# A change to a kernel

A Trainium2 kernel in Tile for eight cores. Each change is traced through the code before it is run; then its result is given, and at the end why.

## The inputs

From the reference program:

~~~python
D_MODEL = 1024
BATCH = 1
SEQ = 256
DEPTH = 1
MOBA_HEADS = 8
MOBA_HEAD_DIM = 64
MOBA_WIDTH = MOBA_HEADS * MOBA_HEAD_DIM
MOBA_BLOCK = 256
MOBA_TOPK = 3
MOBA_Q_CHUNK = 16
ROPE_THETA = 10000.0
GLA_HEADS = 4
GLA_DK = D_MODEL // 4
GLA_DV = D_MODEL // 2
GLA_HEAD_K = GLA_DK // GLA_HEADS
GLA_HEAD_V = GLA_DV // GLA_HEADS
GLA_GATE_RANK = 16
GLA_GATE_NORM = 16.0
GLA_CHUNK = 64
N_BRANCH = 2
RMS_EPS = 1e-6
NEG_INF = -1e30
IN_SPLITS = (
    MOBA_WIDTH, MOBA_WIDTH, MOBA_WIDTH, MOBA_WIDTH,
    GLA_DK, GLA_DK, GLA_DV, GLA_DV,
    GLA_GATE_RANK,
    D_MODEL, D_MODEL,
)
N_IN = sum(IN_SPLITS)
kernel_name = "hybrid_moba_gla_gated_merge"
_drawn_inputs = setup_float32
def setup_float32(seed: int = 0) -> dict:
    key = jax.random.key(0)
    ks = jax.random.split(key, 11)
    nrm = jax.random.normal
    return {
        "x": nrm(ks[0], (BATCH, SEQ, D_MODEL), jnp.float32),
        "norm_in_g": 1.0 + 0.01 * nrm(ks[1], (DEPTH, D_MODEL), jnp.float32),
        "w_in": nrm(ks[2], (DEPTH, D_MODEL, N_IN), jnp.float32) * D_MODEL ** -0.5,
        "b_merge": 0.01 * nrm(ks[3], (DEPTH, N_BRANCH, D_MODEL), jnp.float32),
        "w_gla_fg2": nrm(ks[4], (DEPTH, GLA_GATE_RANK, GLA_DK), jnp.float32) * GLA_GATE_RANK ** -0.5,
        "b_gla_fg": 0.1 * nrm(ks[5], (DEPTH, GLA_DK), jnp.float32),
        "gla_norm_g": 1.0 + 0.01 * nrm(ks[6], (DEPTH, GLA_HEAD_V), jnp.float32),
        "w_proj_a": nrm(ks[7], (DEPTH, MOBA_WIDTH, D_MODEL), jnp.float32) * MOBA_WIDTH ** -0.5,
        "w_proj_b": nrm(ks[8], (DEPTH, GLA_DV, D_MODEL), jnp.float32) * GLA_DV ** -0.5,
        "w_out": nrm(ks[9], (DEPTH, D_MODEL, D_MODEL), jnp.float32) * D_MODEL ** -0.5,
        "norm_f_g": 1.0 + 0.01 * nrm(ks[10], (D_MODEL,), jnp.float32),
    }
def setup_float32(seed=0):
    import zlib
    import numpy as np
    out = dict(_drawn_inputs(seed))
    spreads = {}
    factors = {'norm_in_g': 8.0,
     'b_merge': 43.487,
     'b_gla_fg': 4.095,
     'gla_norm_g': 60.027,
     'norm_f_g': 34.052}
    for name, (base, spread) in spreads.items():
        noise = np.random.default_rng([zlib.crc32(name.encode()), seed]).standard_normal(out[name].shape)
        drawn = base * np.exp(spread * noise) if base else spread * noise
        out[name] = __import__('jax').numpy.asarray(drawn.astype(out[name].dtype))
    for name, factor in factors.items():
        out[name] = (out[name] * factor).astype(out[name].dtype)
    return out
def setup_inputs():
    return {k: jnp.asarray(v).astype(jnp.bfloat16) for k, v in setup_float32(0).items()}
~~~

## The kernel

This version passes the check below.

~~~python
import ml_dtypes
import numpy as np
import concourse.bass as bass
from concourse import mybir
F32 = mybir.dt.float32
BF = mybir.dt.bfloat16
U16 = mybir.dt.uint16
ACT = mybir.ActivationFunctionType
ALU = mybir.AluOpType
AX = mybir.AxisListType
GROUPS = [list(range(8))]
COLS8 = ("core_a", "core_b", "hbm")
HEAD4 = ("core_a", "core_b")
EMAX = 2.0**115
def input_shard_spec():
    return {
        "w_proj_a": (None, None, COLS8),
        "w_proj_b": (None, None, COLS8),
        "w_out": (None, None, COLS8),
        "b_merge": (None, None, COLS8),
        "w_gla_fg2": (None, None, HEAD4),
        "b_gla_fg": (None, HEAD4),
        "gla_norm_g": (None, "hbm"),
        "norm_f_g": (COLS8,),
    }
def _rope_tables():
    half = 32
    inv = 1.0 / (10000.0 ** (np.arange(half, dtype=np.float64) / half))
    ang = np.arange(256, dtype=np.float64)[None, :] * inv[:, None]
    cos, sin = np.cos(ang), np.sin(ang)
    c = np.concatenate([cos, cos], 0)
    s = np.concatenate([sin, -sin], 0)
    tab = np.stack([np.concatenate([c * 0.125, c], 0), np.concatenate([s * 0.125, s], 0)], 1)
    return tab.astype(ml_dtypes.bfloat16)
def _sum_tables():
    s = np.arange(128)[:, None]
    t = np.arange(128)[None, :]
    upto = lambda e: (s <= e).astype(np.float64)
    leaf = upto(t) - upto(t // 32 * 32 + 15)
    j64, j32 = np.arange(64)[None, :], np.arange(64)[None, :]
    n, j = j32 // 32, j32 % 32
    q = [upto(64 + j64) - upto(63), upto(64 * n + 32 + j) - upto(64 * n + 31), upto(t)]
    k = [upto(63) - upto(j64), upto(64 * n + 31) - upto(64 * n + j), upto(127) - upto(t)]
    q[0], k[0] = np.broadcast_to(q[0], (128, 64)), np.broadcast_to(k[0], (128, 64))
    return np.concatenate([leaf, *q, -leaf, *k], 1).astype(ml_dtypes.bfloat16)
def kernel(tc, ins, outs):
    nc = tc.nc
    x, out = ins["x"][0], outs[0][0]
    rope = nc.inline_tensor(_rope_tables(), name="rope_tab")
    sums = nc.inline_tensor(_sum_tables(), name="sum_tab")
    W = ins["w_in"][0].rearrange("(p k) n -> p k n", k=8)
    V, A, G, PE, SP = nc.vector, nc.scalar, nc.gpsimd, nc.tensor, nc.sync
    mm = PE.matmul
    with (
        tc.sbuf_pool(name="sb", bufs=1) as sb,
        tc.psum_pool(name="ps", bufs=8) as pp,
        tc.manual_schedule(),
    ):
        def ps(shape, dt=F32):
            return pp.tile(shape, dt, tag="ps", name="pst")
        def T(shape, dt, name):
            return sb.tile(shape, dt, name=name)
        OAB = T([128, 8, 256], BF, "OAB")
        M = T([128, 8, 256], BF, "M")
        F = T([128, 8, 260], U16, "F")
        xt = [T([128, 1024], BF, f"xt{i}") for i in range(2)]
        g_in = T([128, 8], BF, "g_in")
        w_gf = T([128, 8, 32], BF, "w_gf")
        w_gqk = T([128, 8, 128], BF, "w_gqk")
        w_mqk = T([128, 8, 128], BF, "w_mqk")
        w_gv = T([128, 8, 128], BF, "w_gv")
        w_mv = T([128, 8, 64], BF, "w_mv")
        w_gate = T([128, 8, 128], BF, "w_gate")
        w_ga = T([128, 8, 128], BF, "w_ga")
        w_gb = T([128, 8, 128], BF, "w_gb")
        rt = T([128, 2, 256], BF, "rt")
        cst = T([128, 2, 384], BF, "cst")
        wpab = T([128, 8, 128], BF, "wpab")
        wo = T([128, 8, 128], BF, "wo")
        xres = T([128, 2, 128], BF, "xres")
        wfg = T([128, 64], BF, "wfg")
        bfg = T([128, 64], BF, "bfg")
        gng = T([128, 1], BF, "gng")
        bm = T([128, 2], BF, "bm")
        gf = T([128, 128], BF, "gf")
        SP.dma_start(out=xt[0][:], in_=x[0:128, :])
        A.dma_start(out=g_in[:], in_=ins["norm_in_g"][0].rearrange("(p k) -> p k", k=8))
        A.dma_start(out=xt[1][:], in_=x[128:256, :])
        A.preload_act_table_set("natural_log_exp_and_others")
        pid = SP.partition_id()
        par = pid % 2
        head = pid // 2
        SP.dma_start(out=w_gf[:, :, 0:16], in_=W[:, :, 3584:3600])
        def wload(tile, specs):
            at = 0
            for off, n in specs:
                SP.dma_start(out=tile[:, :, at : at + n], in_=W[:, :, bass.ds(off, n)])
                at += n
        wload(w_gqk, [(head * 64 + 2048, 64), (head * 64 + 2304, 64)])
        wload(w_mqk, [(pid * 64, 64), (pid * 64 + 512, 64)])
        SP.dma_start(out=cst[:], in_=sums[:, :].rearrange("p (a c) -> p a c", a=2))
        SP.dma_start(out=rt[:], in_=rope[:, :, :])
        wload(w_gate, [(pid * 64 + 1536, 64), (pid * 64 + 3072, 64)])
        wload(w_gv, [(pid * 64 + 2560, 64), (head * 128 + 64 - par * 64 + 2560, 64)])
        wload(w_mv, [(pid * 64 + 1024, 64)])
        wload(w_ga, [(pid * 128 + 3600, 128)])
        wload(w_gb, [(pid * 128 + 4624, 128)])
        SP.dma_start(out=wpab[0:64], in_=ins["w_proj_a"][0].rearrange("(k p) n -> p k n", p=64))
        SP.dma_start(out=wpab[64:128], in_=ins["w_proj_b"][0].rearrange("(k p) n -> p k n", p=64))
        SP.dma_start(out=xres[:], in_=x.rearrange("(a p) d -> p a d", p=128)[:, :, bass.ds(pid * 128, 128)])
        ones = T([128, 128], BF, "ones")
        ident = T([128, 128], BF, "ident")
        onesf = T([128, 128], F32, "onesf")
        perm = T([128, 128], BF, "perm")
        tri = T([128, 128], BF, "tri")
        msk = T([128, 128], U16, "msk")
        zero = T([128, 512], BF, "zero")
        V.memset(zero[:], 0.0)
        V.memset(wfg[:], 0.0)
        V.memset(w_gf[:, :, 16:32], 0.0)
        G.memset(ones[:], 1.0)
        G.affine_select(out=ident[:], in_=ones[:], pattern=[[-1, 128]], compare_op=ALU.is_equal, fill=0.0, base=0, channel_multiplier=1)
        for g in range(4):
            G.dma_start(out=wfg[32 * g : 32 * g + 16, :], in_=ins["w_gla_fg2"][0])
        V.memset(onesf[:], 1.0)
        epsb = T([128, 1], F32, "epsb")
        V.memset(epsb[:], 1e-6)
        eps64 = T([128, 1], F32, "eps64")
        V.memset(eps64[:], 64e-6)
        qb_ = T([64, 256], BF, "qb_")
        kb_ = T([64, 256], BF, "kb_")
        V.memset(qb_[:], 0.0)
        V.memset(kb_[:], 0.0)
        Ab = T([128, 3, 128], BF, "Ab")
        V.memset(Ab[:], 0.0)
        def warm(n, w=512):
            t = ps([128, w])
            for _ in range(n):
                mm(t[:], zero[:, 0:128], zero[:, 0:w], start=True, stop=True, skip_group_check=True)
        warm(5)
        pv = perm[:].rearrange("p (b h i) -> p b h i", b=2, h=2)
        iv = ident[:].rearrange("p (b h i) -> p b h i", b=2, h=2)
        G.tensor_copy(pv[:, :, 0, :], iv[:, :, 1, :])
        G.tensor_copy(pv[:, :, 1, :], iv[:, :, 0, :])
        G.dma_start(out=bfg[:], in_=ins["b_gla_fg"][0].partition_broadcast(128))
        G.affine_select(out=tri[:], in_=zero[:, 0:128], pattern=[[-1, 128]], compare_op=ALU.is_ge, fill=-1e30, base=0, channel_multiplier=1)
        G.affine_select(out=msk[:].bitcast(BF), in_=ones[:], pattern=[[1, 128]], compare_op=ALU.is_ge, fill=0.0, base=0, channel_multiplier=-1)
        with tc.collective(replica_groups=GROUPS, shared_outs=[OAB[:], M[:], F[:]], sems=4) as cc:
            s1, s2, s3, s4 = cc.sems
            hT = T([128, 8, 256], BF, "hT")
            G8 = T([128, 8, 128], BF, "G8")
            ssq = T([128, 4], F32, "ssq")
            rstd = T([128, 2], F32, "rstd")
            lnx = T([128, 2], F32, "lnx")
            junk = T([128, 1024], BF, "junk")
            junk2 = T([128, 512], BF, "junk2")
            R = T([128, 256], F32, "R")
            dg = T([128, 2, 128], F32, "dg")
            rb = ps([128, 256])
            gfp = ps([128, 256])
            V.tensor_copy(G8[:], g_in[:].unsqueeze(2).to_broadcast([128, 8, 128]))
            tps = []
            for i in range(2):
                tp = ps([128, 8, 128], BF)
                xv = xt[i][:].rearrange("t (p k) -> t k p", k=8)
                for k in range(8):
                    PE.transpose(tp[:, k, :], xv[:, k, :], ident[:])
                tps.append(tp)
            A.activation(junk[:], xt[0][:], ACT.Square, accum_out=ssq[:, 0:1])
            A.activation(junk[:, 0:512], xt[1][:, 0:512], ACT.Square, accum_out=ssq[:, 1:2])
            V.scalar_tensor_tensor(junk2[:], xt[1][:, 512:1024], 1.0, xt[1][:, 512:1024], ALU.mult, ALU.mult, accum_out=ssq[:, 2:3])
            V.tensor_scalar(ssq[:, 3:4], ssq[:, 2:3], 1.0 / 1024, 1e-6, ALU.mult, ALU.add)
            V.tensor_tensor(hT[:, :, 0:128], tps[0][:], G8[:], ALU.mult)
            V.tensor_tensor(hT[:, :, 128:256], tps[1][:], G8[:], ALU.mult)
            A.activation(lnx[:, 0:1], ssq[:, 0:1], ACT.Ln, bias=epsb[:], scale=1.0 / 1024)
            A.activation(lnx[:, 1:2], ssq[:, 1:2], ACT.Ln, bias=ssq[:, 3:4], scale=1.0 / 1024)
            A.activation(rstd[:], lnx[:], ACT.Exp, scale=-0.5)
            A.mul(dg[:, 0, :], ident[:], rstd[:, 0:1])
            G.tensor_scalar(dg[:, 1, :], ident[:], rstd[:, 1:2], None, ALU.mult)
            gfT = T([128, 256], BF, "gfT")
            for i in range(2):
                tk = slice(128 * i, 128 * i + 128)
                for k in range(2):
                    for g in range(4):
                        mm(gfp[32 * g : 32 * g + 32, tk], w_gf[:, 2 * g + k, :], hT[:, 2 * g + k, tk], start=(k == 0), stop=(k == 1), tile_position=(0, 32 * g), skip_group_check=True)
            A.copy(gfT[:], gfp[:])
            for i in range(2):
                mm(rb[:, 128 * i : 128 * i + 128], onesf[:], dg[:, i, :], start=True, stop=True)
            A.copy(R[:], rb[:])
            def projT(w, n, *between):
                t = ps([n, 256])
                for k in range(8):
                    mm(t[:], w[:, k, :], hT[:, k, :], start=(k == 0), stop=(k == 7))
                    if k == 3 and between:
                        between[0]()
                return t
            def projN(w, n, evac):
                for i in range(2):
                    t = ps([128, n])
                    for k in range(8):
                        mm(t[:], hT[:, k, 128 * i : 128 * i + 128], w[:, k, :], start=(k == 0), stop=(k == 7))
                    evac(i, t)
            gngf = T([128, 1], F32, "gngf")
            nbm = T([128, 2], F32, "nbm")
            zp = [ps([128, 64]) for _ in range(2)]
            def zmm():
                for i in range(2):
                    mm(zp[i][:], gfT[:, 128 * i : 128 * i + 128], wfg[:], start=True, stop=True)
            gqkp = projT(w_gqk, 128, zmm)
            z = T([128, 2, 64], F32, "z")
            za = T([128, 2, 64], F32, "za")
            L = T([128, 2, 64], BF, "L")
            for i in range(2):
                V.scalar_tensor_tensor(z[:, i], zp[i][:], rstd[:, i : i + 1], bfg[:], ALU.mult, ALU.add)
            A.activation(za[:], z[:], ACT.Abs)
            V.tensor_scalar(z[:], z[:], 0.0, None, ALU.min)
            A.activation(za[:], za[:], ACT.Exp, scale=-1.0)
            A.activation(za[:], za[:], ACT.Ln, bias=1.0)
            gqk = T([128, 256], BF, "gqk")
            V.tensor_tensor(L[:], z[:], za[:], ALU.subtract)
            V.tensor_tensor(gqk[:], gqkp[:], R[:], ALU.mult)
            mqkp = projT(w_mqk, 128)
            mqk = T([128, 256], BF, "mqk")
            A.copy(mqk[:], mqkp[:])
            RT = T([128, 2, 256], BF, "RT")
            t12 = T([128, 2, 256], BF, "t12")
            G.tensor_tensor(RT[:], rt[:], R[:].unsqueeze(1).to_broadcast([128, 2, 256]), ALU.mult)
            G.dma_start(out=gng[64:128, :], in_=ins["gla_norm_g"][0].rearrange("(p o) -> p o", o=1))
            G.dma_start(out=bm[:], in_=ins["b_merge"][0].rearrange("b p -> p b"))
            G.dma_start(out=gf[:], in_=ins["norm_f_g"][:].partition_broadcast(128))
            G.tensor_copy(gngf[64:128, :], gng[64:128, :])
            G.tensor_scalar(nbm[:], bm[:], -1.0, None, ALU.mult)
            El = T([128, 256], BF, "El")
            Ev = T([128, 384], BF, "Ev")
            Dl = ps([128, 256])
            Dv = ps([128, 384])
            sides = [slice(0, 64), slice(64, 128)]
            for i in range(2):
                for a, pr in enumerate(sides):
                    mm(Dl[pr, 128 * i : 128 * i + 128], L[:, i], cst[:, a, 0:128], start=True, stop=True)
            A.activation(El[:], Dl[:], ACT.Exp, scale=1.0 / 16)
            for i in range(2):
                for a, pr in enumerate(sides):
                    o = Dv[pr, 0:256].rearrange("p (l t w) -> p t l w", l=2, t=2)[:, i]
                    mm(o, L[:, i], cst[:, a, 128:256], start=True, stop=True)
            for a, pr in enumerate(sides):
                mm(Dv[pr, 256:384], L[:, 1 - a], cst[:, a, 256:384], start=True, stop=True)
            A.activation(Ev[:], Dv[:], ACT.Exp, scale=1.0 / 16)
            V.tensor_tensor(t12[:], mqk[:].unsqueeze(1).to_broadcast([128, 2, 256]), RT[:], ALU.mult)
            qkp = [ps([64, 256]) for _ in range(2)]
            qkr = [T([64, 256], BF, f"qkr{s}") for s in range(2)]
            def rotary():
                for a, pr in enumerate(sides):
                    mm(qkp[a][:], ident[:, pr], t12[:, 0, :], start=True, stop=False)
                    mm(qkp[a][:], perm[:, pr], t12[:, 1, :], start=False, stop=True)
            gtp = projT(w_gate, 128, rotary)
            zg = T([128, 256], F32, "zg")
            eg = T([128, 256], F32, "eg")
            Gt = T([128, 256], F32, "Gt")
            for a in range(2):
                A.copy(qkr[a][:], qkp[a][:])
            qr, kr = qkr
            ql = T([64, 256], BF, "ql")
            kl = T([64, 256], BF, "kl")
            qa_ = T([64, 128], BF, "qa_")
            ka_ = T([64, 128], BF, "ka_")
            qc_ = T([64, 128], BF, "qc_")
            kc_ = T([64, 128], BF, "kc_")
            def v4(ap, w, side):
                return ap.rearrange("p (n h w) -> p n h w", h=2, w=w)[:, :, side, :]
            def v3(ap, w):
                return ap.rearrange("p (n w) -> p n w", w=w)
            V.tensor_scalar(El[:], El[:], EMAX, 1.0 / EMAX, ALU.min, ALU.max)
            V.tensor_tensor(ql[:], El[0:64, :], gqk[0:64, :], ALU.mult)
            V.tensor_tensor(kl[:], El[64:128, :], gqk[64:128, :], ALU.mult)
            V.tensor_tensor(v4(qb_[:], 64, 1), v3(Ev[0:64, 0:128], 64), v4(gqk[0:64, :], 64, 1), ALU.mult)
            V.tensor_tensor(v4(kb_[:], 64, 0), v3(Ev[64:128, 0:128], 64), v4(gqk[64:128, :], 64, 0), ALU.mult)
            V.tensor_tensor(v3(qc_[:], 32), v3(Ev[0:64, 128:256], 32), v4(gqk[0:64, :], 32, 1), ALU.mult)
            V.tensor_tensor(v3(kc_[:], 32), v3(Ev[64:128, 128:256], 32), v4(gqk[64:128, :], 32, 0), ALU.mult)
            V.tensor_tensor(qa_[:], Ev[0:64, 256:384], gqk[0:64, 128:256], ALU.mult)
            V.tensor_tensor(ka_[:], Ev[64:128, 256:384], gqk[64:128, 0:128], ALU.mult)
            V.tensor_tensor(zg[:], gtp[:], R[:], ALU.mult)
            A.activation(eg[:], zg[:], ACT.Exp, scale=-1.0)
            Sp = ps([128, 384])
            mm(Sp[:, 0:128], ident[:], tri[:], start=True, stop=False, skip_group_check=True)
            mm(Sp[:, 256:384], ident[:], tri[:], start=False, stop=False, skip_group_check=True)
            mm(Sp[:, 0:128], qr[:, 0:128], kr[:, 0:128], start=False, stop=False, skip_group_check=True)
            mm(Sp[:, 128:256], qr[:, 128:256], kr[:, 0:128], start=False, stop=False, skip_group_check=True)
            mm(Sp[:, 256:384], qr[:, 128:256], kr[:, 128:256], start=False, stop=True, skip_group_check=True)
            Ap = ps([128, 3, 128])
            mm(Ap[:, 0, :], kb_[:, 0:128], qb_[:, 0:128], start=True, stop=False, skip_group_check=True)
            mm(Ap[:, 2, :], kb_[:, 128:256], qb_[:, 128:256], start=False, stop=False, skip_group_check=True)
            mm(Ap[:, 1, :], ka_[:], qa_[:], start=False, stop=False, skip_group_check=True)
            for t in range(2):
                for j in range(2):
                    c = 32 * (2 * t + j)
                    mm(Ap[64 * j : 64 * j + 32, 2 * t, 64 * j + 32 : 64 * j + 64], kc_[:, c : c + 32], qc_[:, c : c + 32], start=False, stop=False, skip_group_check=True)
                for j in range(4):
                    c = 32 * (4 * t + j)
                    mm(Ap[32 * j : 32 * j + 32, 2 * t, 32 * j : 32 * j + 32], kl[:, c : c + 32], ql[:, c : c + 32], start=False, stop=(t == 1 and j == 3), skip_group_check=True)
            nmx = T([128, 2], F32, "nmx")
            lsum = T([128, 2], F32, "lsum")
            rl = T([128, 2], F32, "rl")
            Pb = T([128, 384], BF, "Pb")
            parts = ((0, 128), (128, 384))
            def pexp(i):
                a0, a1 = parts[i]
                A.activation(Pb[:, a0:a1], Sp[:, a0:a1], ACT.Exp, bias=nmx[:, i : i + 1], accum_out=lsum[:, i : i + 1])
            for i, (a0, a1) in enumerate(parts):
                V.tensor_reduce(nmx[:, i : i + 1], Sp[:, a0:a1], AX.X, ALU.max, negate=True)
            V.tensor_scalar(eg[:], eg[:], 2.0**60, None, ALU.min)
            pexp(0)
            A.activation(eg[:], eg[:], ACT.Ln, bias=1.0)
            pexp(1)
            A.activation(eg[:], eg[:], ACT.Exp, scale=-1.0)
            for t in (0, 2):
                V.copy_predicated(Ab[:, t, :], msk[:], Ap[:, t, :])
            G.tensor_tensor(Gt[:], zg[:], eg[:], ALU.mult)
            vg = T([128, 2, 128], BF, "vg")
            vm = T([128, 2, 64], BF, "vm")
            projN(w_gv, 128, lambda i, t: A.mul(vg[:, i, :], t[:], rstd[:, i : i + 1]))
            A.copy(Ab[:, 1, :], Ap[:, 1, :])
            zz = T([128, 2, 256], F32, "zz")
            gp = []
            def sig1(j):
                V.tensor_tensor(zz[:, j], gp[j][:], R[:], ALU.mult)
                A.activation(zz[:, j], zz[:, j], ACT.Exp, scale=-1.0, bias=nbm[:, j : j + 1])
            def sig2(j):
                V.tensor_scalar(zz[:, j], zz[:, j], 2.0**60, None, ALU.min)
                A.activation(zz[:, j], zz[:, j], ACT.Ln, bias=1.0)
                A.activation(zz[:, j], zz[:, j], ACT.Exp, scale=-1.0)
            obp = ps([128, 256])
            mm(obp[:], vg[:, 0, :], Ab[:, 0:2, :], start=True, stop=False, skip_group_check=True)
            mm(obp[:, 128:256], vg[:, 1, :], Ab[:, 2, :], start=False, stop=True, skip_group_check=True)
            sq = T([128, 256], BF, "sq")
            A.activation(sq[:], obp[:], ACT.Square)
            for i, (a0, a1) in enumerate(parts):
                V.reciprocal(rl[:, i : i + 1], lsum[:, i : i + 1])
                V.tensor_scalar(Pb[:, a0:a1], Pb[:, a0:a1], rl[:, i : i + 1], None, ALU.mult)
            projN(w_mv, 64, lambda i, t: V.tensor_scalar(vm[:, i, :], t[:], rstd[:, i : i + 1], None, ALU.mult))
            ssp = ps([128, 256])
            mm(ssp[:], ones[:], sq[:], start=True, stop=True)
            PTp = ps([128, 384], BF)
            for j in range(3):
                PE.transpose(PTp[:, 128 * j : 128 * j + 128], Pb[:, 128 * j : 128 * j + 128], ident[:])
            PT = T([128, 384], BF, "PT")
            V.tensor_copy(PT[:], PTp[:])
            oap = ps([64, 256])
            mm(oap[:], vm[:, 0, :], PT[:, 0:256], start=True, stop=False, skip_group_check=True)
            mm(oap[:, 128:256], vm[:, 1, :], PT[:, 256:384], start=False, stop=True, skip_group_check=True)
            lno = T([128, 256], F32, "lno")
            ro = T([128, 256], F32, "ro")
            obg = T([128, 256], F32, "obg")
            oa = T([64, 256], BF, "oa")
            ob = T([128, 256], BF, "ob")
            A.activation(lno[64:128, :], ssp[64:128, :], ACT.Ln, bias=eps64[64:128, :], scale=1.0 / 128)
            A.activation(ro[64:128, :], lno[64:128, :], ACT.Exp, scale=-0.5)
            V.tensor_tensor(oa[:], oap[:], Gt[0:64, :], ALU.mult)
            gp.append(projT(w_ga, 128))
            sig1(0)
            V.scalar_tensor_tensor(obg[64:128, :], obp[0:64, :], gngf[64:128, :], Gt[64:128, :], ALU.mult, ALU.mult)
            V.tensor_tensor(ob[64:128, :], obg[64:128, :], ro[64:128, :], ALU.mult)
            mg = T([128, 256], BF, "mg")
            fin = T([128, 260], U16, "fin")
            inc1 = cc.remote_dma_broadcast_einops(OAB[0:64], oa[:], remote_sem=s1, repeat="R p t -> S p R t")
            inc2 = cc.remote_dma_broadcast_einops(OAB[64:128], ob[64:128, :], remote_sem=s2, repeat="R p t -> S p R t")
            G.dma_start(out=wo[:], in_=ins["w_out"][0].rearrange("(k p) n -> p k n", p=128))
            gp.append(projT(w_gb, 128))
            sig2(0)
            sig1(1)
            sig2(1)
            cc.wait_inc(s1, inc1, acquire=[OAB[0:64]])
            yap = ps([128, 256])
            for r in range(8):
                mm(yap[:], wpab[0:64, r, :], OAB[0:64, r, :], start=(r == 0), stop=(r == 7))
            ym = T([128, 2, 256], F32, "ym")
            V.tensor_tensor(ym[:, 0], yap[:], zz[:, 0], ALU.mult)
            cc.wait_inc(s2, inc2, acquire=[OAB[64:128]])
            for i in range(2):
                tk = slice(128 * i, 128 * i + 128)
                ybp = ps([128, 128])
                for r in range(8):
                    mm(ybp[:], wpab[64:128, r, :], OAB[64:128, r, tk], start=(r == 0), stop=(r == 7))
                V.tensor_tensor(ym[:, 1, tk], ybp[:], zz[:, 1, tk], ALU.mult)
                V.tensor_tensor(mg[:, tk], ym[:, 0, tk], ym[:, 1, tk], ALU.add)
            inc3 = cc.remote_dma_broadcast_einops(M[:], mg[:], remote_sem=s3, repeat="R p t -> S p R t")
            cc.wait_inc(s3, inc3, acquire=[M[:]])
            warm(7)
            op = [ps([128, 128]) for _ in range(2)]
            for i in range(2):
                mm(op[i][:], ident[:], xres[:, i], start=True, stop=False)
            for i in range(2):
                for r in range(8):
                    mm(op[i][:], M[:, r, 128 * i : 128 * i + 128], wo[:, r, :], start=False, stop=(r == 7))
                A.activation(junk[:, 0:128], op[i][:], ACT.Square, accum_out=fin[:, 256 + 2 * i : 258 + 2 * i].bitcast(F32))
                V.tensor_tensor(fin[:, 128 * i : 128 * i + 128].bitcast(BF), op[i][:], gf[:], ALU.mult)
            inc4 = cc.remote_dma_broadcast_einops(F[:], fin[:], remote_sem=s4, repeat="R p t -> S p R t")
            cc.wait_inc(s4, inc4, acquire=[F[:]])
        tot = T([128, 2], F32, "tot")
        lnf = T([128, 2], F32, "lnf")
        rf = T([128, 2], F32, "rf")
        V.tensor_reduce(tot[:], F[:, :, 256:260].bitcast(F32).rearrange("p r i -> p i r"), AX.X, ALU.add)
        A.activation(lnf[:], tot[:], ACT.Ln, bias=epsb[:], scale=1.0 / 1024)
        A.activation(rf[:], lnf[:], ACT.Exp, scale=-0.5)
        yo = T([128, 2, 1024], BF, "yo")
        for i, r0, eng, q in ((0, 0, V, SP), (1, 0, A, A), (0, 4, V, SP), (1, 4, V, SP)):
            src = F[:, r0 : r0 + 4, 128 * i : 128 * i + 128].bitcast(BF)
            cs = slice(128 * r0, 128 * r0 + 512)
            dst = yo[:, i, cs].rearrange("p (r d) -> p r d", r=4)
            if eng is V:
                V.tensor_scalar(dst, src, rf[:, i : i + 1], None, ALU.mult)
            else:
                A.mul(dst, src, rf[:, i : i + 1])
            q.dma_start(out=out[128 * i : 128 * i + 128, cs], in_=yo[:, i, cs])
~~~

## The check

Each version is built for the chip and then run in the instruction-level simulator with its race detector on. The run must end, and the outputs must be finite and agree with the reference within bounds. A version can fail by a data race, a semaphore race, a deadlock, NaN or inf, wrong values, a read of memory that it has not written, or a refusal by the build. The simulator fills memory that was never written with NaN and refuses most reads of bytes that still belong to an earlier tile. Tile gives a tile its slot at its first write; tiles of one tag take their slots in the order in which the code first writes them, while other ready work may be reordered; a deadlock over slots is found when the kernel is built.

## Change 1, to the kernel above

~~~diff
--- before.py
+++ after.py
@@ -32,22 +32,10 @@
     s = np.concatenate([sin, -sin], 0)
     tab = np.stack([np.concatenate([c * 0.125, c], 0), np.concatenate([s * 0.125, s], 0)], 1)
     return tab.astype(ml_dtypes.bfloat16)
-def _sum_tables():
-    s = np.arange(128)[:, None]
-    t = np.arange(128)[None, :]
-    upto = lambda e: (s <= e).astype(np.float64)
-    leaf = upto(t) - upto(t // 32 * 32 + 15)
-    j64, j32 = np.arange(64)[None, :], np.arange(64)[None, :]
-    n, j = j32 // 32, j32 % 32
-    q = [upto(64 + j64) - upto(63), upto(64 * n + 32 + j) - upto(64 * n + 31), upto(t)]
-    k = [upto(63) - upto(j64), upto(64 * n + 31) - upto(64 * n + j), upto(127) - upto(t)]
-    q[0], k[0] = np.broadcast_to(q[0], (128, 64)), np.broadcast_to(k[0], (128, 64))
-    return np.concatenate([leaf, *q, -leaf, *k], 1).astype(ml_dtypes.bfloat16)
 def kernel(tc, ins, outs):
     nc = tc.nc
     x, out = ins["x"][0], outs[0][0]
     rope = nc.inline_tensor(_rope_tables(), name="rope_tab")
-    sums = nc.inline_tensor(_sum_tables(), name="sum_tab")
     W = ins["w_in"][0].rearrange("(p k) n -> p k n", k=8)
     V, A, G, PE, SP = nc.vector, nc.scalar, nc.gpsimd, nc.tensor, nc.sync
     mm = PE.matmul
@@ -83,9 +71,13 @@
         gng = T([128, 1], BF, "gng")
         bm = T([128, 2], BF, "bm")
         gf = T([128, 128], BF, "gf")
+        V.memset(wfg[:], 0.0)
+        V.memset(w_gf[:, :, 16:32], 0.0)
         SP.dma_start(out=xt[0][:], in_=x[0:128, :])
         A.dma_start(out=g_in[:], in_=ins["norm_in_g"][0].rearrange("(p k) -> p k", k=8))
         A.dma_start(out=xt[1][:], in_=x[128:256, :])
+        A.dma_start(out=wfg[:].rearrange("(g p) n -> g p n", g=4)[:, 0:16, :], in_=ins["w_gla_fg2"][0].unsqueeze(0).to_broadcast([4, 16, 64]))
+        A.dma_start(out=bfg[:], in_=ins["b_gla_fg"][0].partition_broadcast(128))
         A.preload_act_table_set("natural_log_exp_and_others")
         pid = SP.partition_id()
         par = pid % 2
@@ -98,13 +90,15 @@
                 at += n
         wload(w_gqk, [(head * 64 + 2048, 64), (head * 64 + 2304, 64)])
         wload(w_mqk, [(pid * 64, 64), (pid * 64 + 512, 64)])
-        SP.dma_start(out=cst[:], in_=sums[:, :].rearrange("p (a c) -> p a c", a=2))
         SP.dma_start(out=rt[:], in_=rope[:, :, :])
         wload(w_gate, [(pid * 64 + 1536, 64), (pid * 64 + 3072, 64)])
         wload(w_gv, [(pid * 64 + 2560, 64), (head * 128 + 64 - par * 64 + 2560, 64)])
         wload(w_mv, [(pid * 64 + 1024, 64)])
+        SP.dma_start(out=gng[64:128, :], in_=ins["gla_norm_g"][0].rearrange("(p o) -> p o", o=1))
+        SP.dma_start(out=bm[:], in_=ins["b_merge"][0].rearrange("b p -> p b"))
         wload(w_ga, [(pid * 128 + 3600, 128)])
         wload(w_gb, [(pid * 128 + 4624, 128)])
+        SP.dma_start(out=gf[:], in_=ins["norm_f_g"][:].partition_broadcast(128))
         SP.dma_start(out=wpab[0:64], in_=ins["w_proj_a"][0].rearrange("(k p) n -> p k n", p=64))
         SP.dma_start(out=wpab[64:128], in_=ins["w_proj_b"][0].rearrange("(k p) n -> p k n", p=64))
         SP.dma_start(out=xres[:], in_=x.rearrange("(a p) d -> p a d", p=128)[:, :, bass.ds(pid * 128, 128)])
@@ -113,15 +107,10 @@
         onesf = T([128, 128], F32, "onesf")
         perm = T([128, 128], BF, "perm")
         tri = T([128, 128], BF, "tri")
-        msk = T([128, 128], U16, "msk")
         zero = T([128, 512], BF, "zero")
         V.memset(zero[:], 0.0)
-        V.memset(wfg[:], 0.0)
-        V.memset(w_gf[:, :, 16:32], 0.0)
         G.memset(ones[:], 1.0)
         G.affine_select(out=ident[:], in_=ones[:], pattern=[[-1, 128]], compare_op=ALU.is_equal, fill=0.0, base=0, channel_multiplier=1)
-        for g in range(4):
-            G.dma_start(out=wfg[32 * g : 32 * g + 16, :], in_=ins["w_gla_fg2"][0])
         V.memset(onesf[:], 1.0)
         epsb = T([128, 1], F32, "epsb")
         V.memset(epsb[:], 1e-6)
@@ -142,18 +131,33 @@
         iv = ident[:].rearrange("p (b h i) -> p b h i", b=2, h=2)
         G.tensor_copy(pv[:, :, 0, :], iv[:, :, 1, :])
         G.tensor_copy(pv[:, :, 1, :], iv[:, :, 0, :])
-        G.dma_start(out=bfg[:], in_=ins["b_gla_fg"][0].partition_broadcast(128))
         G.affine_select(out=tri[:], in_=zero[:, 0:128], pattern=[[-1, 128]], compare_op=ALU.is_ge, fill=-1e30, base=0, channel_multiplier=1)
-        G.affine_select(out=msk[:].bitcast(BF), in_=ones[:], pattern=[[1, 128]], compare_op=ALU.is_ge, fill=0.0, base=0, channel_multiplier=-1)
         with tc.collective(replica_groups=GROUPS, shared_outs=[OAB[:], M[:], F[:]], sems=4) as cc:
             s1, s2, s3, s4 = cc.sems
+            sel = G.affine_select
+            cq, ck = cst[:, 0], cst[:, 1]
+            mid = T([128, 128], BF, "mid")
+            upto = cq[:, 256:384]
+            past = ck[:, 256:384]
+            def blk(ap, side, w):
+                return ap.rearrange("p (n h w) -> p n h w", h=2, w=w)[:, :, side, :]
+            def tri3(ap, w):
+                return ap.rearrange("p (n w) -> p n w", w=w)
+            sel(out=upto, in_=ones[:], pattern=[[1, 128]], compare_op=ALU.is_ge, fill=0.0, base=0, channel_multiplier=-1)
+            sel(out=tri3(mid[:], 32), in_=tri3(ones[:], 32), pattern=[[32, 4], [0, 32]], compare_op=ALU.is_ge, fill=0.0, base=15, channel_multiplier=-1)
+            G.tensor_tensor(cq[:, 0:128], upto, mid[:], ALU.subtract)
+            G.tensor_tensor(ck[:, 0:128], mid[:], upto, ALU.subtract)
+            sel(out=past, in_=ones[:], pattern=[[-1, 128]], compare_op=ALU.is_ge, fill=0.0, base=-1, channel_multiplier=1)
+            for w, at in ((64, 128), (32, 192)):
+                n = 64 // w
+                sel(out=tri3(cq[:, at : at + 64], w), in_=blk(upto, 1, w), pattern=[[-2 * w, n], [0, w]], compare_op=ALU.is_ge, fill=0.0, base=-w, channel_multiplier=1)
+                sel(out=tri3(ck[:, at : at + 64], w), in_=blk(past, 0, w), pattern=[[2 * w, n], [0, w]], compare_op=ALU.is_ge, fill=0.0, base=w - 1, channel_multiplier=-1)
             hT = T([128, 8, 256], BF, "hT")
             G8 = T([128, 8, 128], BF, "G8")
-            ssq = T([128, 4], F32, "ssq")
+            ssq = T([128, 2], F32, "ssq")
             rstd = T([128, 2], F32, "rstd")
             lnx = T([128, 2], F32, "lnx")
             junk = T([128, 1024], BF, "junk")
-            junk2 = T([128, 512], BF, "junk2")
             R = T([128, 256], F32, "R")
             dg = T([128, 2, 128], F32, "dg")
             rb = ps([128, 256])
@@ -167,13 +171,10 @@
                     PE.transpose(tp[:, k, :], xv[:, k, :], ident[:])
                 tps.append(tp)
             A.activation(junk[:], xt[0][:], ACT.Square, accum_out=ssq[:, 0:1])
-            A.activation(junk[:, 0:512], xt[1][:, 0:512], ACT.Square, accum_out=ssq[:, 1:2])
-            V.scalar_tensor_tensor(junk2[:], xt[1][:, 512:1024], 1.0, xt[1][:, 512:1024], ALU.mult, ALU.mult, accum_out=ssq[:, 2:3])
-            V.tensor_scalar(ssq[:, 3:4], ssq[:, 2:3], 1.0 / 1024, 1e-6, ALU.mult, ALU.add)
+            A.activation(junk[:], xt[1][:], ACT.Square, accum_out=ssq[:, 1:2])
             V.tensor_tensor(hT[:, :, 0:128], tps[0][:], G8[:], ALU.mult)
             V.tensor_tensor(hT[:, :, 128:256], tps[1][:], G8[:], ALU.mult)
-            A.activation(lnx[:, 0:1], ssq[:, 0:1], ACT.Ln, bias=epsb[:], scale=1.0 / 1024)
-            A.activation(lnx[:, 1:2], ssq[:, 1:2], ACT.Ln, bias=ssq[:, 3:4], scale=1.0 / 1024)
+            A.activation(lnx[:], ssq[:], ACT.Ln, bias=epsb[:], scale=1.0 / 1024)
             A.activation(rstd[:], lnx[:], ACT.Exp, scale=-0.5)
             A.mul(dg[:, 0, :], ident[:], rstd[:, 0:1])
             G.tensor_scalar(dg[:, 1, :], ident[:], rstd[:, 1:2], None, ALU.mult)
@@ -225,9 +226,6 @@
             RT = T([128, 2, 256], BF, "RT")
             t12 = T([128, 2, 256], BF, "t12")
             G.tensor_tensor(RT[:], rt[:], R[:].unsqueeze(1).to_broadcast([128, 2, 256]), ALU.mult)
-            G.dma_start(out=gng[64:128, :], in_=ins["gla_norm_g"][0].rearrange("(p o) -> p o", o=1))
-            G.dma_start(out=bm[:], in_=ins["b_merge"][0].rearrange("b p -> p b"))
-            G.dma_start(out=gf[:], in_=ins["norm_f_g"][:].partition_broadcast(128))
             G.tensor_copy(gngf[64:128, :], gng[64:128, :])
             G.tensor_scalar(nbm[:], bm[:], -1.0, None, ALU.mult)
             El = T([128, 256], BF, "El")
@@ -309,19 +307,22 @@
             for i, (a0, a1) in enumerate(parts):
                 V.tensor_reduce(nmx[:, i : i + 1], Sp[:, a0:a1], AX.X, ALU.max, negate=True)
             V.tensor_scalar(eg[:], eg[:], 2.0**60, None, ALU.min)
+            A.copy(Ab[:, 1, :], Ap[:, 1, :])
+            for t in (0, 2):
+                V.copy_predicated(Ab[:, t, :], upto.bitcast(U16), Ap[:, t, :])
             pexp(0)
+            vg = T([128, 2, 128], BF, "vg")
+            vm = T([128, 2, 64], BF, "vm")
+            def gvout(i, t):
+                if i == 0:
+                    A.mul(vg[:, i, :], t[:], rstd[:, i : i + 1])
+                else:
+                    V.tensor_scalar(vg[:, i, :], t[:], rstd[:, i : i + 1], None, ALU.mult)
+            projN(w_gv, 128, gvout)
             A.activation(eg[:], eg[:], ACT.Ln, bias=1.0)
             pexp(1)
             A.activation(eg[:], eg[:], ACT.Exp, scale=-1.0)
-            for t in (0, 2):
-                V.copy_predicated(Ab[:, t, :], msk[:], Ap[:, t, :])
-            G.tensor_tensor(Gt[:], zg[:], eg[:], ALU.mult)
-            vg = T([128, 2, 128], BF, "vg")
-            vm = T([128, 2, 64], BF, "vm")
-            projN(w_gv, 128, lambda i, t: A.mul(vg[:, i, :], t[:], rstd[:, i : i + 1]))
-            A.copy(Ab[:, 1, :], Ap[:, 1, :])
             zz = T([128, 2, 256], F32, "zz")
-            gp = []
             def sig1(j):
                 V.tensor_tensor(zz[:, j], gp[j][:], R[:], ALU.mult)
                 A.activation(zz[:, j], zz[:, j], ACT.Exp, scale=-1.0, bias=nbm[:, j : j + 1])
@@ -337,17 +338,15 @@
             for i, (a0, a1) in enumerate(parts):
                 V.reciprocal(rl[:, i : i + 1], lsum[:, i : i + 1])
                 V.tensor_scalar(Pb[:, a0:a1], Pb[:, a0:a1], rl[:, i : i + 1], None, ALU.mult)
-            projN(w_mv, 64, lambda i, t: V.tensor_scalar(vm[:, i, :], t[:], rstd[:, i : i + 1], None, ALU.mult))
+            V.tensor_tensor(Gt[:], zg[:], eg[:], ALU.mult)
+            gp = [projT(w_ga, 128)]
             ssp = ps([128, 256])
             mm(ssp[:], ones[:], sq[:], start=True, stop=True)
+            projN(w_mv, 64, lambda i, t: V.tensor_scalar(vm[:, i, :], t[:], rstd[:, i : i + 1], None, ALU.mult))
             PTp = ps([128, 384], BF)
             for j in range(3):
                 PE.transpose(PTp[:, 128 * j : 128 * j + 128], Pb[:, 128 * j : 128 * j + 128], ident[:])
             PT = T([128, 384], BF, "PT")
-            V.tensor_copy(PT[:], PTp[:])
-            oap = ps([64, 256])
-            mm(oap[:], vm[:, 0, :], PT[:, 0:256], start=True, stop=False, skip_group_check=True)
-            mm(oap[:, 128:256], vm[:, 1, :], PT[:, 256:384], start=False, stop=True, skip_group_check=True)
             lno = T([128, 256], F32, "lno")
             ro = T([128, 256], F32, "ro")
             obg = T([128, 256], F32, "obg")
@@ -355,33 +354,37 @@
             ob = T([128, 256], BF, "ob")
             A.activation(lno[64:128, :], ssp[64:128, :], ACT.Ln, bias=eps64[64:128, :], scale=1.0 / 128)
             A.activation(ro[64:128, :], lno[64:128, :], ACT.Exp, scale=-0.5)
+            V.scalar_tensor_tensor(obg[64:128, :], obp[0:64, :], gngf[64:128, :], Gt[64:128, :], ALU.mult, ALU.mult)
+            V.tensor_copy(PT[:], PTp[:])
+            V.tensor_tensor(ob[64:128, :], obg[64:128, :], ro[64:128, :], ALU.mult)
+            oap = ps([64, 256])
+            mm(oap[:], vm[:, 0, :], PT[:, 0:256], start=True, stop=False, skip_group_check=True)
+            mm(oap[:, 128:256], vm[:, 1, :], PT[:, 256:384], start=False, stop=True, skip_group_check=True)
             V.tensor_tensor(oa[:], oap[:], Gt[0:64, :], ALU.mult)
-            gp.append(projT(w_ga, 128))
-            sig1(0)
-            V.scalar_tensor_tensor(obg[64:128, :], obp[0:64, :], gngf[64:128, :], Gt[64:128, :], ALU.mult, ALU.mult)
-            V.tensor_tensor(ob[64:128, :], obg[64:128, :], ro[64:128, :], ALU.mult)
             mg = T([128, 256], BF, "mg")
             fin = T([128, 260], U16, "fin")
+            inc2 = cc.remote_dma_broadcast_einops(OAB[64:128], ob[64:128, :], remote_sem=s2, repeat="R p t -> S p R t")
             inc1 = cc.remote_dma_broadcast_einops(OAB[0:64], oa[:], remote_sem=s1, repeat="R p t -> S p R t")
-            inc2 = cc.remote_dma_broadcast_einops(OAB[64:128], ob[64:128, :], remote_sem=s2, repeat="R p t -> S p R t")
             G.dma_start(out=wo[:], in_=ins["w_out"][0].rearrange("(k p) n -> p k n", p=128))
             gp.append(projT(w_gb, 128))
+            sig1(0)
+            sig1(1)
             sig2(0)
-            sig1(1)
             sig2(1)
+            cc.wait_inc(s2, inc2, acquire=[OAB[64:128]])
             cc.wait_inc(s1, inc1, acquire=[OAB[0:64]])
-            yap = ps([128, 256])
+            ym = T([128, 2, 256], F32, "ym")
+            yp = [ps([128, 256]) for _ in range(2)]
             for r in range(8):
-                mm(yap[:], wpab[0:64, r, :], OAB[0:64, r, :], start=(r == 0), stop=(r == 7))
-            ym = T([128, 2, 256], F32, "ym")
-            V.tensor_tensor(ym[:, 0], yap[:], zz[:, 0], ALU.mult)
-            cc.wait_inc(s2, inc2, acquire=[OAB[64:128]])
+                mm(yp[1][:], wpab[64:128, r, :], OAB[64:128, r, :], start=(r == 0), stop=(r == 7))
             for i in range(2):
                 tk = slice(128 * i, 128 * i + 128)
-                ybp = ps([128, 128])
                 for r in range(8):
-                    mm(ybp[:], wpab[64:128, r, :], OAB[64:128, r, tk], start=(r == 0), stop=(r == 7))
-                V.tensor_tensor(ym[:, 1, tk], ybp[:], zz[:, 1, tk], ALU.mult)
+                    mm(yp[0][:, tk], wpab[0:64, r, :], OAB[0:64, r, tk], start=(r == 0), stop=(r == 7))
+            V.tensor_tensor(ym[:, 1], yp[1][:], zz[:, 1], ALU.mult)
+            for i in range(2):
+                tk = slice(128 * i, 128 * i + 128)
+                V.tensor_tensor(ym[:, 0, tk], yp[0][:, tk], zz[:, 0, tk], ALU.mult)
                 V.tensor_tensor(mg[:, tk], ym[:, 0, tk], ym[:, 1, tk], ALU.add)
             inc3 = cc.remote_dma_broadcast_einops(M[:], mg[:], remote_sem=s3, repeat="R p t -> S p R t")
             cc.wait_inc(s3, inc3, acquire=[M[:]])
~~~

### Trace

1. Hunks, in order.
 - `_sum_tables` and the inline tensor `sums` go.
 - The `wfg` and `w_gf` memsets move ahead of all DMAs. `wfg` is filled by one ACT DMA through `wfg[:].rearrange("(g p) n -> g p n", g=4)[:, 0:16, :]`. `bfg` moves to ACT.
 - The `cst` load goes; `gng`, `bm` and `gf` move to SP.
 - `msk` and the four GpSimd `wfg` DMAs go.
 - `cst` is built by GpSimd selects, with a new tile `mid`.
 - `ssq` shrinks to two columns and `junk2` goes.
 - `copy_predicated` takes `upto.bitcast(U16)`; the evacuations of `w_gv` are split between ACT and Vector.
 - `projT(w_ga)`, `Gt`, the `obg` and `ob` lines and `sig1` are reordered.
 - The two broadcasts and their two waits swap order. `yap` and `ybp` become `yp[0]` and `yp[1]`.

2. Do the selects reproduce the old table?
 - `upto`: value t - s >= 0, so s <= t, as before.
 - `mid`: 32n + 15 - s >= 0. So `cq[:, 0:128]` is `upto - mid`, the old leaf, and `ck[:, 0:128]` is its negative.
 - `past`: s - t - 1 >= 0, so s > t, which equals upto(127) - upto(t).
 - w=64, at=128, n=1: columns 64..127 of `upto` kept where s - 64 >= 0 give upto(64+j) - upto(63). `past` columns 0..63 kept where 63 - s >= 0 give upto(63) - upto(j).
 - w=32, at=192, n=2: at n=1 the q side is s <= 96+j and s >= 96; the k side is s > 64+j and s <= 95. Both match.
 - Column spans 0-128, 128-192, 192-256 and 256-384 fill all 384 columns on both sides, so nothing in `cst` stays unwritten.

3. GpSimd reads `upto` and `mid` right after writing them. Each Q7 core serves its own 16 partitions, and no select reads another partition. The operands are all SBUF bf16. The matmuls on `cst` come later and depend on these tracked writes.

4. Is the mask the same? The old `msk` held ones where t - s >= 0, and `upto` holds exactly that. A bf16 1.0 viewed as U16 is 0x3F80, nonzero; 0.0 is zero. The innermost step is one element of equal size, so the bitcast keeps shape [128, 128].

5. Statistics: `junk[:]` takes both Squares on ACT and nobody reads it. `ssq[:, 0:1]` and `ssq[:, 1:2]` are both written before the one Ln, whose scale 1/1024 and bias 1e-6 give the same value as before.

6. PSUM slots, eight of tag "ps". First writes in order: warm, tp0, tp1, gfp, rb, gqkp, zp0, zp1, mqkp, Dl, Dv, gtp, qkp0, qkp1, Sp, Ap, gv0, gv1, obp, gp0, ssp, vm0, vm1, PTp, oap, gp1, yp1, yp0, warm, op0, op1.
 - The longer-lived `gp0` is 20th, so with slots taken in turn its slot is wanted by the 28th, `yp0`. Its reader `sig1(0)` comes before that on Vector.
 - `obp`, 19th, ends at `obg`, before `yp1`.
 - With slots taken in turn, vm1 succeeds `Sp`, whose last reader is `pexp(1)`. ACT reaches it after `A.mul(vg[:, 0])`, which needs only gv0.
 - With slots taken in turn, PTp succeeds `Ap`, read by the ACT copy and the two predicated copies, none waiting on later PE work.
 - With slots taken in turn, gp1 needs gv1, released by `gvout` on Vector, whose predecessors are the predicated copies. No cycle.

7. Cross-engine order around `ssp`: PE waits for `sq`, ACT for `obp`, PE for `vg` and `Ab`. Vector's `vm` evacuations wait for PE after `ssp`; its `ob` waits for `ro`. Each chain points backwards in program order. `sig1` refers to `gp`, bound at `gp = [projT(w_ga, 128)]` before its first call.

8. `yp[0]` holds two column groups in one bank. Columns 0..127 run r = 0..7 and stop; then r = 0 of columns 128..255 clears the bits of the bank, not the data. The first group is finished, so its sums stay. The Vector reads are written after both groups.

9. Semaphores: `inc2` is still met on `s2`, `inc1` on `s1`. Both waits precede the first PE read of `OAB`, and swapping two separate semaphores mixes no increments.

10. Moved small loads: `gng`, `bm` and `gf` are loaded on SP before `gngf`, `nbm` and the multiply into `fin` read them. `bfg` is loaded before `z`. The `w_gf` memset covers columns 16..31, disjoint from the load into 0..15.

11. Now the `wfg` DMA. Which partitions does it name? The `wfg` tile is [128, 64]. The view has dims g (4, step 32 partitions), p (16, step 1 partition) and n (64). The partition axis therefore spans two dims, and the second steps whole partitions. The source is [4, 16, 64], so the shapes agree and a flat reading would give rows 32g..32g+15, as the removed loop did.

12. The Trainium skill (DMA: Bandwidth & Descriptors) states that an SBUF-side DMA pattern whose non-leading dim steps whole partitions builds and runs but mis-addresses: the partition comes from dim 0 only, and later steps go on inside that partition's row. Then only rows 0, 32, 64 and 96 receive their first 128 bytes, and p = 1..15 run past the row into other tiles' bytes. Rows 1..15 of each group keep the memset zero.

13. Consequence: `mm(zp[i][:], gfT..., wfg[:])` would then contract with one gate rank of 16, so `z`, `L` and the decay exponents change, finite but wrong. The removed four DMAs kept the partition in dim 0. The page exempts only a destination walked through a DGE shape register, and the printed lines show none. Whether the simulator reads the view flat is not shown.

14. Weighing: the tables, mask, slots, semaphores and PSUM groups all close. The one open place is the two-dim partition view of `wfg`, which by the DMA rule mis-addresses on every schedule. Overwriting neighbouring tiles is a secondary effect dependent on placement. The forecast is wrong values through the forget gate, with real room for a pass if the view is walked flat.

Verdict before the run: it gives wrong values (chance of passing: 46 in 100).

### Result

The version read memory that it had not written, or went out of bounds.

~~~text
concourse.bass_interp.WorkerFailure: Worker process crashed during simulation: 1 (exit code 1), 2 (exit code 1), 3 (exit code 1), 4 (exit code 1), 5 (exit code 1), 6 (exit code 1), 7 (exit code 1), 8 (exit code 1)
Worker 1 raised ValueError: wfg_121: access pattern [[2048, 4], [1, 1024]] at element offset 0, with 2-byte elements, spans bytes [0, 2048) of each partition, counted from the tensor's first byte there, but the tensor's bytes there are [0, 128). On trn2 a run past the end does not wrap into the next partition: it lands on whatever is allocated after the tensor in the same one. Keep the access inside the tensor, or allocate one tensor that covers the whole range
(The other workers' errors are in this exception's `raised`, and on stderr.)
~~~

## Trying a fix

Steps 11 and 12 found this fault. The message's 4 steps of 2048 elements are g, 32 rows of 64; its run of 1024 is p and n merged, 2048 bytes against the 128 of a `wfg` row. Each group needs its own DMA with p leading.

~~~diff
--- before.py
+++ after.py
@@ -77,5 +77,6 @@
         A.dma_start(out=g_in[:], in_=ins["norm_in_g"][0].rearrange("(p k) -> p k", k=8))
         A.dma_start(out=xt[1][:], in_=x[128:256, :])
-        A.dma_start(out=wfg[:].rearrange("(g p) n -> g p n", g=4)[:, 0:16, :], in_=ins["w_gla_fg2"][0].unsqueeze(0).to_broadcast([4, 16, 64]))
+        for g in range(4):
+            A.dma_start(out=wfg[32 * g : 32 * g + 16, :], in_=ins["w_gla_fg2"][0])
         A.dma_start(out=bfg[:], in_=ins["b_gla_fg"][0].partition_broadcast(128))
         A.preload_act_table_set("natural_log_exp_and_others")
~~~

Each DMA now covers 16 partitions from 32g and one 64-element row in each, so none leaves the tile. They stay on the ACT queue, follow the `wfg` memset and write disjoint rows. The table selects, the bitcast mask and the swapped broadcasts were hidden by the crash. Their arithmetic closes when recounted, so a pass is likely, with some room for a refused three-dim select view. Chance of passing: 88 in 100.

The patched version passed the check.

The run confirms that, with the four sliced DMAs, all eight cores finish with matching outputs and no race is reported; the patched version was not run on a chip. The patch cures the fault and adds no order. It gives up the single DMA for `wfg` but keeps the load on ACT ahead of `bfg`. The other hunks passed together; none is proven by a run of its own.

## Why change 1 failed

The deciding rule is in the Trainium skill (DMA: Bandwidth & Descriptors): a DMA's SBUF side takes its partition from dim 0 only, and later steps are applied within that same partition. Before the change, the removed loop named one group per DMA, so dim 0 walked its 16 partitions and each row stayed inside the tile. By the same page a chip is harmed too: bytes after `wfg` in partitions 0, 32, 64 and 96 are overwritten, and rows 1 to 15 of each group stay zero.

The trace in hindsight. Steps 11 and 12 found the line and the mechanism, so the error is one of ranking, in steps 13 and 14. Step 12 already says that p = 1..15 "run past the row into other tiles' bytes", which is the out-of-bounds access. Step 14 then demoted it: "Overwriting neighbouring tiles is a secondary effect dependent on placement." Only the victim depends on placement; that the access leaves a 128-byte row is fixed by the shapes.

Step 13 assumed that the run would get as far as wrong values, and step 14 left room for a flat reading, with the verdict giving a pass 46 in 100. The check's printed list does not name an access outside a tensor, but the result shows that the simulator refuses one, and 16 rows of 128 bytes against one row of 128 shows the overrun on paper. The refusal came during the simulation, before any output was compared.

For the rest of the change, the deciding steps 2, 4, 6 and 8 hold; the patched version keeps the code that they trace, and it passed in the simulator.

To carry over. When several DMAs into SBUF are merged through a rearranged view, work out the byte span of the dims after dim 0, from their steps and counts, and compare it with one partition's row of the tile. If one of them steps partitions, the access leaves the tensor, and it is refused before any output is compared; the page exempts only a destination walked through a DGE shape register.
